# Decoder step: convolution block, multi-window cached attention and two MLPs

A Trainium2 kernel in Tile, and a series of changes to it. Each change is traced through the code, then its result is given.

The kernel keeps the residual `x` for 320 tokens in SBUF and multiplies by streamed weights, each split into a high and a low `F32R` part by `act` and `dve` from a `raw` ring that `sp` fills. In the attention phase the steps of every head and `wo_steps` are entered in `todo` with a position; `sorted(todo, key=lambda e: e[:2])` orders the entries by position and then by the order in which they were added. Head h has its nine projections at 36h to 36h + 35, its "k" pieces in the same span, and `side(h, t0)` with `t0 = 36 * (h + 1)`. Cached pieces pass through four `spread` slots as `fetch` on `sp`, `mult` on `pool` and `total` on `dve`, and `wo_steps` read the finished `oh` and `ol` from position 289 on. The framework derives the waits that the data needs from the order in which the code reads and writes each tile.

## The inputs

The reference program's inputs, by name, type and shape:

~~~text
x_prompt: float32 [1, 256, 2048]
x_sample: float32 [8, 8, 2048]
state_conv: float32 [1, 8, 30, 2048]
cache_kv_w128: float32 [1, 8, 128, 2, 8, 128]
cache_kv_w512: float32 [1, 8, 512, 2, 8, 128]
cache_kv_w2048: float32 [1, 8, 2048, 2, 8, 128]
norm_mix: float32 [2, 2048]
norm_mlp: float32 [2, 2048]
norm_final: float32 [2048]
conv_w_pw1: float32 [1, 2048, 4096]
conv_b_pw1: float32 [1, 4096]
conv_w_dw: float32 [1, 31, 2048]
conv_b_dw: float32 [1, 2048]
conv_ln_g: float32 [1, 2048]
conv_ln_b: float32 [1, 2048]
conv_w_pw2: float32 [1, 2048, 2048]
conv_b_pw2: float32 [1, 2048]
attn_w_qkv: float32 [1, 2048, 9216]
attn_w_o: float32 [1, 1024, 2048]
mlp_w1: float32 [2, 2048, 8192]
mlp_w2: float32 [2, 8192, 2048]
~~~

## The kernel

This version passes the check below. Parts that the changes do not touch are left out, as marked.

~~~python
from contextlib import ExitStack
import concourse.bass as bass
import concourse.tile as tile
from concourse import mybir
from concourse._compat import with_exitstack
import concourse._compat as _compat
def _warn_once_fixed(msg, *args, **kwargs):
    kwargs.pop("level", None)
    pass
_compat.warn_once_per_call_stack = _warn_once_fixed
_compat.log.warn_once_per_call_stack = _warn_once_fixed
try:
    import concourse.bass as _b
    _b.log.warn_once_per_call_stack = _warn_once_fixed
except Exception:
    pass
F32 = mybir.dt.float32
F32R = mybir.dt.float32r
BF = mybir.dt.bfloat16
AF = mybir.ActivationFunctionType
OP = mybir.AluOpType
AX = mybir.AxisListType
D = 2048
KB = D // 128
SEQ = 256
NB = 8
NS = 8
T = SEQ + NB * NS
H = 8
G = 3
CW = 31
HALO = CW - 1
SEG = HALO + 8
NSEG = T // 8
RMS_EPS = 1e-6
LN_EPS = 1e-5
NEG = -1e30
SCALE = 128 ** -0.5
WINDOWS = (128, 512, 2048)
DILATIONS = (1, 4, 16)
QKV_ORDER = ((0, 2), (2, 0), (2, 1), (2, 2), (1, 0), (1, 1), (1, 2), (0, 0), (0, 1))
NKEY = 768
NPE = 640
NNEW = 192
HA = 7
PE_FIRST = 2
V_MIX = (0, 16)
V_MLP = (32, 48)
V_FIN = 64
V_BPW1 = 80
V_BDW = 112
V_LNG = 128
V_LNB = 144
V_BPW2 = 160
V_N = 176
C_ID = 0
C_I2 = 128
C_SEL = 192
C_MN = 200
C_N = C_MN + NNEW
B_ID = 0
B_MS = 128
B_MP = B_MS + NPE
B_N = B_MP + 1152
CV_TAPS = {14: (11, 12), 15: (11, 12)}
@with_exitstack
def decoder_step(ctx: ExitStack, tc: tile.TileContext, I, O):
    nc = tc.nc
    pe, act, dve, pool, sp = nc.tensor, nc.scalar, nc.vector, nc.gpsimd, nc.sync
    consts = ctx.enter_context(tc.tile_pool(name="consts", bufs=1))
    rings = ctx.enter_context(tc.tile_pool(name="rings", bufs=3))
    small = ctx.enter_context(tc.tile_pool(name="small", bufs=2))
    big = ctx.enter_context(tc.tile_pool(name="big", bufs=1))
    tmps = [tc.tile_pool(name="tmp", bufs=2)]
    tmp = tmps[0].__enter__()
    psum = ctx.enter_context(tc.tile_pool(name="psum", bufs=3, space=bass.MemoryType.PSUM))
    x = consts.tile([128, KB, T], F32, name="x")
    vecs = consts.tile([128, V_N], F32, name="vecs")
    act.dma_start(vecs[:, :V_BPW1], I["vecs"][:, :V_BPW1])
    ones = consts.tile([128, 128], F32, name="ones")
    pool.memset(ones, 1.0)
    cst = consts.tile([128, C_N], F32, name="cst")
    ident = cst[:, C_ID:C_ID + 128]
    i2 = cst[:, C_I2:C_I2 + 64]
    sel = cst[:, C_SEL:C_SEL + 8]
    def vec(o):
        return vecs[:, o:o + 1]
    def mm_tile():
        return psum.tile([128, 512], F32, name="mm", bufs=3)
    def s_tile():
        return psum.tile([128, 512], F32, name="s", bufs=3)
    def o_tile():
        return psum.tile([128, 1024], F32, name="o", bufs=1)
    def load(src, units=16):
        raw = rings.tile([128, 2048], F32, name="raw", bufs=4)
        sp.dma_start(raw[:, :units * 128], src)
        return raw
    def split(raw, u0, units):
        n = units * 128
        wh = rings.tile([128, 1024], F32R, name="wh", bufs=4)
        wl = rings.tile([128, 1024], F32R, name="wl", bufs=4)
        r = raw[:, u0 * 128:u0 * 128 + n]
        act.activation(wh[:, :n], r, AF.Copy)
        dve.tensor_sub(wl[:, :n], r, wh[:, :n])
        return wh, wl
    class Chunk:
        def __init__(self, src, units=16):
            self.raw, self.units, self.parts = load(src, units), units, {}
        def part(self, p):
            if p not in self.parts:
                self.parts[p] = split(self.raw, 8 * p, min(8, self.units - 8 * p))
            return self.parts[p]
        def __getitem__(self, u):
            wh, wl = self.part(u // 8)
            c = (u % 8) * 128
            return wh[:, c:c + 128], wl[:, c:c + 128]
    def mm3(ps, w, xh, xl, start, stop):
        wh, wl = w
        pe.matmul(ps, wh, xh, start=start, stop=False)
        pe.matmul(ps, wh, xl, start=False, stop=False)
        pe.matmul(ps, wl, xh, start=False, stop=stop)
    def split_in(hi, lo, src, scale=None):
        if scale is None:
            act.activation(hi, src, AF.Copy)
            dve.tensor_sub(lo, src, hi)
        else:
            act.activation(hi, src, AF.Copy, scale=scale)
            dve.scalar_tensor_tensor(lo, src, scale, hi, op0=OP.mult, op1=OP.subtract)
    tiny = consts.tile([128, 2], F32, name="tiny")
    def rsqrt(out, v, after=None, temps=None):
        if after is not None:
            act.activation(tiny[:, 0:1], after, AF.Sqrt)
        s, y = temps or (tmp.tile([128, T], F32, name="q", bufs=2) for _ in range(2))
        act.activation(s, v, AF.Sqrt)
        if after is not None:
            act.activation(tiny[:, 1:2], s[:, :1], AF.Sigmoid)
        dve.reciprocal(y, s)
        dve.tensor_mul(s, y, y)
        dve.scalar_tensor_tensor(s, s, -0.5, v, op0=OP.mult, op1=OP.mult)
        dve.scalar_tensor_tensor(out, s, 1.5, y, op0=OP.add, op1=OP.mult)
    def tokens(acc, n, eps):
        ps = s_tile()
        rs = small.tile([128, 4, 4], F32, name="rs", bufs=1)
# ... lines 144 to 155 left out
        dg = tmp.tile([128, T], F32, name="q", bufs=2)
# ... lines 157 to 164 left out
    class Norm:
        def __init__(self, gain):
            self.gain = gain
            self.acc = small.tile([128, T], F32, name="acc", bufs=1)
            self.n = 0
        def add(self, kb, sq=None, eng=dve):
            if self.n == 0:
                act.activation(self.acc, x[:, kb], AF.Square)
            else:
                if sq is None:
                    sq = tmp.tile([128, T], F32, name="sq", bufs=2)
                act.activation(sq, x[:, kb], AF.Square)
                eng.tensor_add(self.acc, self.acc, sq)
            self.n += 1
        def split(self, kb, hi, lo):
            split_in(hi[:, kb], lo[:, kb], x[:, kb], vec(self.gain + kb))
        def finish(self, temps=None):
            ps = s_tile()
            pe.matmul(ps[:, :T], ones, self.acc, start=True, stop=True)
            v, *rest = temps or [tmp.tile([128, T], F32, name="sg", bufs=2)]
            dve.tensor_scalar(v, ps[:, :T], 1.0 / D, RMS_EPS, op0=OP.mult, op1=OP.add)
            self.r = small.tile([128, T], F32, name="r", bufs=1)
            rsqrt(self.r, v, temps=rest)
    def weave(a, b):
        i = j = 0
        while i < len(a) or j < len(b):
            if j * len(a) <= i * len(b) and j < len(b) or i == len(a):
                b[j]()
                j += 1
            else:
                a[i]()
                i += 1
    if True:
        xh = big.tile([128, KB, T], F32R, name="bh")
        xl = big.tile([128, KB, T], F32R, name="bl")
        ah = big.tile([128, KB, T], F32R, name="ah")
        al = big.tile([128, KB, T], F32R, name="al")
# ... lines 202 to 220 left out
        with tc.tile_pool(name="conv", bufs=1) as conv:
            w1 = {j: Chunk(I["pw1"][2 + j]) for j in (1, 0)}
            wdw = conv.tile([128, KB * CW], F32, name="wdw")
            sp.dma_start(wdw, I["wdw"])
            sts = {}
            def state(f):
                q = f // 4
                if q not in sts:
                    sts[q] = conv.tile([128, 4, NB * HALO], F32, name="st", bufs=2)
                    sp.dma_start(sts[q], I["st"][:, 4 * q:4 * q + 4])
                return sts[q][:, f % 4].rearrange("p (b r) -> p b r", b=NB)
            state(0)
            r0 = small.tile([128, T], F32, name="r", bufs=1)
            act.activation(r0, pr, AF.Copy)
            for kb in range(KB):
                t = conv.tile([128, T], F32, name="pacc", bufs=4)
# ... lines 237 to 239 left out
            d = big.tile([128, KB, T], F32, name="bh")
            stats = o_tile()
            gates = []
            negm = conv.tile([128, T], F32, name="negm")
            wbuf = big.tile([128, 3, NSEG, SEG], F32, name="bl")
            def glu_steps(f):
                box = {}
                def half(j, k):
                    def go():
                        if f == 0:
                            if k == 0:
                                box[j] = conv.tile([128, T], F32, name="pacc", bufs=4)
                                dve.tensor_mul(box[j], ps0[j], r0)
                            return
                        if f == 1 and k == 0:
                            box["w"] = w1[j]
                            box[j] = mm_tile()[:, :T]
                        elif k == 0:
                            box["w"] = Chunk(I["pw1"][2 * f + j])
                            box[j] = mm_tile()[:, :T]
                        for kt in range(8 * k, 8 * k + 8):
                            mm3(box[j], box["w"][kt], ah[:, kt], al[:, kt], kt == 0, kt == KB - 1)
                    return go
                def gate():
                    box["s"] = sg = tmp.tile([128, T], F32, name="sg", bufs=2)
                    gates.append(sg)
                    act.activation(sg, box[1], AF.Sigmoid, bias=vec(V_BPW1 + KB + f))
                def rest():
                    gl = conv.tile([128, HALO + T], F32, name="gl", bufs=2)
# ... lines 269 to 283 left out
            def dw(f, k):
                return wdw[:, f * CW + k:f * CW + k + 1]
            def seg(a):
                return a.rearrange("p (a b) -> p a b", b=8)
            def tap_steps(fs):
# ... lines 289 to 291 left out
                def win(f, k):
                    return wbuf[:, f % 3, :, k:k + 8]
                def begin():
                    for f in fs:
                        box[f] = s_tile()
                        box["p", f] = pa = conv.tile([128, T], F32, name="pacc", bufs=4)
                        act.activation(seg(pa), win(f, k_pool), AF.Identity, scale=dw(f, k_pool), bias=vec(V_BDW + f))
                        if n_pe:
                            box["pe"] = mm_tile()
                            pe_taps(0, PE_FIRST)
                def pe_taps(a, b):
                    for i in range(a, min(b, n_pe)):
                        f, = fs
                        dg = conv.tile([128, 128], F32, name="dg", bufs=8)
                        act.activation(dg, ident, AF.Copy, scale=dw(f, n_dve + i))
                        pe.matmul(seg(box["pe"][:, :T]), dg, win(f, n_dve + i), start=(i == 0), stop=(i == n_pe - 1))
                def pool_taps(i):
                    n = CW - k_pool - 1
                    for k in range(k_pool + 1 + n * i // n_dve, k_pool + 1 + n * (i + 1) // n_dve):
                        for f in fs:
                            pa = box["p", f]
                            pr_ = conv.tile([128, T], F32, name="prod", bufs=4)
                            act.activation(seg(pr_), win(f, k), AF.Copy, scale=dw(f, k))
                            pool.tensor_add(pa, pa, pr_)
                def tap(k):
                    def go():
                        n = max(0, n_pe - PE_FIRST)
                        pool_taps(k)
                        pe_taps(PE_FIRST + n * k // n_dve, PE_FIRST + n * (k + 1) // n_dve)
                        for f in fs:
                            a = seg(box[f][:, :T])
                            if k:
                                dve.scalar_tensor_tensor(a, win(f, k), dw(f, k), a, op0=OP.mult, op1=OP.add)
                            elif f < 2:
                                dve.tensor_scalar(a, win(f, k), dw(f, k), None, op0=OP.mult)
                            else:
                                dve.scalar_tensor_tensor(a, win(f, k), dw(f, k), seg(negm), op0=OP.mult, op1=OP.add)
                    return go
                def end():
                    for f in fs:
# ... lines 332 to 340 left out
                        sq = tmp.tile([128, T], F32, name="sq", bufs=2)
# ... lines 342 to 351 left out
        e1 = small.tile([128, T], F32, name="acc", bufs=1)
        v = tmp.tile([128, T], F32, name="sg", bufs=2)
        t = tmp.tile([128, T], F32, name="sq", bufs=2)
# ... lines 355 to 358 left out
        rstd = small.tile([128, T], F32, name="r", bufs=1)
        rsqrt(rstd, v, gates[-1][:, :1])
        dve.tensor_mul(e1, e1, rstd)
        tb = big.tile([128, KB, T], F32, name="bl")
        ps4 = [mm_tile()[:, :T] for _ in range(3)] + [s_tile()[:, :T]]
        def pw2a(q):
            if q < 0:
                return
            w = Chunk(I["pw2a"][q])
            for j in range(4):
                kt = 4 * q + j
                for ob in range(4):
                    mm3(ps4[ob], w[4 * j + ob], ah[:, kt], al[:, kt], kt == 0, kt == KB - 1)
        for kb in range(KB):
# ... lines 373 to 375 left out
            sg = tmp.tile([128, T], F32, name=("sg", "q", "sq")[kb % 3], bufs=2)
# ... lines 377 to 382 left out
        bh = big.tile([128, KB, T], F32R, name="bh")
        bl = big.tile([128, KB, T], F32R, name="bl")
        norm = Norm(V_MLP[0])
        def pw2_out(ob, ps):
            dve.scalar_tensor_tensor(x[:, ob], ps, vec(V_BPW2 + ob), x[:, ob], op0=OP.add, op1=OP.add)
            norm.split(ob, bh, bl)
            norm.add(ob)
# ... lines 390 to 392 left out
        for ob in range(4, KB):
# ... lines 394 to 397 left out
            pw2_out(ob, ps)
    def product(src, hi, lo):
        w = Chunk(src)
        ps = mm_tile()[:, :T]
        for kt in range(KB):
            mm3(ps, w[kt], hi[:, kt], lo[:, kt], kt == 0, kt == KB - 1)
        return ps
    def four(src, ps4, hi, lo, norm):
        for q in range(4):
            w = Chunk(src[q])
            for j in range(4):
                kt = 4 * q + j
                if kt == KB - 1:
                    norm.finish()
                for ob in range(4):
                    mm3(ps4[ob], w[4 * j + ob], hi[:, kt], lo[:, kt], kt == 0, kt == KB - 1)
    def mlp(layer, norm, done):
        hh = big.tile([128, KB, T], F32R, name="ah")
        hl = big.tile([128, KB, T], F32R, name="al")
        for hc in range(4):
            ps4 = []
            for ob in range(KB):
# ... lines 420 to 428 left out
                t = tmp.tile([128, T], F32, name="sg", bufs=2)
                q = tmp.tile([128, T], F32, name="q", bufs=2)
# ... lines 431 to 439 left out
    def done0(ob):
        nxt.split(ob, bh, bl)
        nxt.add(ob)
# ... lines 443 to 446 left out
    with tc.tile_pool(name="attn", bufs=1) as ap:
        oo = big.tile([128, 2, H, T], F32R, name="ah")
        oh, ol = oo[:, 0], oo[:, 1]
        zz = ap.tile([128, 2 * 1024 + 5 * 128], F32R, name="zz")
# ... lines 451 to 454 left out
        spread = big.tile([128, 5, 1024], F32, name="al")
        cb = ap.tile([128, B_N], BF, name="cb")
        pool.dma_start(cb, I["cb"])
        idb = cb[:, B_ID:B_ID + 128]
        B = {}
        def diag(g, c):
            z = zz[:, g * 1024 + c:g * 1024 + c + 1]
            return bass.AP(tensor=z.tensor, offset=z.offset, ap=[list(z.ap[0]), [136, 8], [1, 8]])
        class Stream:
            AHEAD = 3
            def __init__(self):
                self.todo, self.later = [], []
            def add(self, pe_, post=None, chunk=None, part=0):
                self.todo.append((pe_, post, chunk, part))
            def run(self):
# ... lines 470 to 478 left out
                def loads(upto):
                    nonlocal nload
                    while nload < min(upto, len(order)):
                        order[nload].load()
                        nload += 1
                for pe_, post, c, p in self.todo:
# ... lines 485 to 494 left out
                    pe_()
                    last, self.later = self.later, ([post] if post is not None else [])
                    for f in last:
                        f()
                for f in self.later:
                    f()
        class Late:
            def __init__(self, src, units=16):
                self.src, self.units, self.parts, self.raw = src, units, {}, None
                self.parts_n = -(-units // 8)
            def load(self):
                self.raw = load(self.src, self.units)
            def part(self, p):
                if p not in self.parts:
                    self.parts[p] = split(self.raw, 8 * p, min(8, self.units - 8 * p))
                return self.parts[p]
            def __getitem__(self, u):
                wh, wl = self.part(u // 8)
                c = (u % 8) * 128
                return wh[:, c:c + 128], wl[:, c:c + 128]
        def softmax_tail(S, m, rows):
            l = small.tile([128, 1], F32, name="l")
            act.activation(S, S, AF.Exp, bias=m[:rows], accum_out=l[:rows])
            dve.reciprocal(l[:rows], l[:rows])
            dve.tensor_scalar(S, S, l[:rows], None, op0=OP.mult)
        todo = []
        def add(pos, pe_, post=None, chunk=None, part=0):
            todo.append((pos, len(todo), (pe_, post, chunk, part)))
        E2 = {}
        slots = [0]
        def piece(kind, h, b, at):
            n = slots[0]
            slots[0] += 1
            t = spread[:, n % 4]
            def fetch():
                sp.dma_start(t, I[kind + "2"][h, b])
            def mult():
                wide = spread[:, 4]
                pool.partition_broadcast(wide, E2[kind, h, b // 4][32 * (b % 4):32 * (b % 4) + 1, :])
                pool.tensor_mul(t, t, wide)
            def total():
                if b == 0:
                    E2["sum", kind, h] = ap.tile([128, NB * NS], F32, name="t" + kind, bufs=2)
                dve.tensor_reduce(E2["sum", kind, h][:, 8 * b:8 * b + 8], t.rearrange("p (a c) -> p a c", a=8),
                                  axis=AX.X, op=OP.add)
            add(at - 2.9, None, fetch)
            add(at, None, mult)
            add(at + 4, None, total)
        def row(kind, h, half, src):
            r = E2[kind, h, half] = ap.tile([128, 1024], F32, name="R", bufs=2)
            for j in range(4):
                b = 4 * half + j
                sp.dma_start(r[32 * j:32 * j + 1, :], src[8 * b:8 * b + 8, :])
        def scores2(h, t0):
            def go():
                E2["qT", h] = ps = s_tile()
                pe.transpose(ps[:64, :128], B[h, 0, 2][:, SEQ:], ident)
            def post():
                q = ap.tile([64, 128], F32, name="qT")
                act.activation(q, E2["qT", h][:64, :128], AF.Copy)
                for half in range(2):
                    row("k", h, half, q)
            add(t0 + 6, go, post)
            for b in range(NB):
                piece("k", h, b, t0 + 8.2 + 1.75 * b)
        def side(h, t0):
            E = {}
            def step(pos, pe_, post=None, chunk=None, part=0):
                add(t0 + pos, pe_, post, chunk, part)
            def v_t(pos, g):
                def go():
                    if g == 0:
                        E["vn"] = ap.tile([128, 3, 3, 128], F32, name="vn")
                    v = B[h, 2, g]
                    E["vt", g] = ps = s_tile()
                    for kb in range(2):
                        pe.transpose(ps[:, kb * 128:kb * 128 + 128], v[:, kb * 128:kb * 128 + 128], ident)
                    pe.transpose(ps[:64, 256:384], v[:, SEQ:], ident)
                def post():
                    ps, vn = E["vt", g], E["vn"]
                    act.activation(vn[:, g, 0:2], ps[:, :256].rearrange("p (a b) -> p a b", a=2), AF.Copy)
                    act.activation(vn[:64, g, 2], ps[:64, 256:384], AF.Copy)
                step(pos, go, post)
            def q_fill():
                for g in range(2):
                    q = B[h, 0, g][:, SEQ:].rearrange("p (b s) -> p b s", b=NB)
                    act.activation(diag(g, 0), q, AF.Copy)
                    dve.tensor_sub(diag(g, 64), q, diag(g, 0))
            def new_s(pos):
                def go():
                    E["new"] = ps = s_tile()
                    for g in range(G):
                        pe.matmul(ps[:64, g * 64:g * 64 + 64], B[h, 0, g][:, SEQ:], B[h, 1, g][:, SEQ:], start=True,
                                  stop=True)
                def post():
                    E["S"] = S = ap.tile([64, NKEY + NNEW], F32, name="S")
                    E["m"] = small.tile([64, 8], F32, name="m")
                    dve.tensor_add(S[:, NKEY:], E["new"][:64, :NNEW], cst[:64, C_MN:C_MN + NNEW])
                    dve.tensor_reduce(E["m"][:, 0:1], S[:, NKEY:], axis=AX.X, op=OP.max)
                step(pos, go, post)
            def scores2_in(pos):
                def go():
                    E["s2"] = ps = s_tile()
                    pe.transpose(ps[:64, :128], E2["sum", "k", h], ident)
                def post():
                    act.activation(E["S"][:, NPE:NKEY], E["s2"][:64, :128], AF.Copy)
                    dve.tensor_reduce(E["m"][:, 3:4], E["s2"][:64, :128], axis=AX.X, op=OP.max)
                step(pos, go, post)
            def p_s(pos, i):
                n = 128 * (i + 1)
                off = B_MP + (0 if i == 0 else 384)
                gss = ((0, 1, 2),) if i == 0 else ((0, 1), (2,))
                def go():
                    if i == 1:
                        both = o_tile()
                    for gs in gss:
                        E["ps", i, gs] = ps = s_tile() if i == 0 else both[:, 512 * (gs[0] // 2):512 * (gs[0] // 2) + 512]
                        for a, g in enumerate(gs):
                            pe.matmul(ps[:, a * n:a * n + n], B[h, 0, g][:, i * 128:i * 128 + 128], B[h, 1, g][:, :n],
                                      start=True, stop=True)
                def post():
                    if i == 0:
                        sp_ = ap.tile([128, 1536], F32, name="Sp")
                        E["Sp"], E["ptp"] = sp_[:, :768], sp_[:, 768:].rearrange("p (a b) -> p a b", b=128)
                    S = E["Sp"]
                    done = 0
                    for gs in gss:
                        w = len(gs) * n
                        dve.tensor_add(S[:, done:done + w], E["ps", i, gs][:, :w], cb[:, off + done:off + done + w])
                        done += w
                    m = small.tile([128, 1], F32, name="mx")
                    dve.tensor_reduce(m, S[:, :3 * n], axis=AX.X, op=OP.max, negate=True)
                    softmax_tail(S[:, :3 * n], m, 128)
                step(pos, go, post)
            def p_t(pos, i, c0):
                def go():
                    E["pt", i, c0] = ps = s_tile()
                    for c in range(3):
                        pe.transpose(ps[:, c * 128:c * 128 + 128], E["Sp"][:, (c0 + c) * 128:(c0 + c + 1) * 128], ident)
                def post():
                    act.activation(E["ptp"][:, c0:c0 + 3], E["pt", i, c0][:, :384].rearrange("p (a b) -> p a b", a=3), AF.Copy)
                step(pos, go, post)
            def p_o(pos, i):
                n = i + 1
                def go():
                    E["po"] = ps = s_tile()
                    for c in range(3 * n):
                        g, kb = divmod(c, n)
                        pe.matmul(ps[:, :128], E["vn"][:, g, kb], E["ptp"][:, c], start=(c == 0), stop=(c == 3 * n - 1))
                def post():
                    cs = slice(i * 128, i * 128 + 128)
                    split_in(oh[:, h, cs], ol[:, h, cs], E["po"][:, :128])
                step(pos, go, post)
            C0 = {0: (0, 512), 2: (512, 128)}
            def qk(k, *pos):
                c = Late(I["k0"][h], 8) if k == 2 else Late(I["k1"][h, k])
                first, last = k in C0, k in (1, 2)
                c0, n = C0[k if first else 0]
                g = (1, 1, 0)[k]
                nb = 8 if k == 2 else 2
                def half(p):
                    b0 = 0 if k == 2 else (0 if first else 4) + 2 * p
                    done = last and (k == 2 or p == 1)
                    def go():
                        if first and p == 0:
                            E["qk"] = ps = s_tile()
                            pe.matmul(ps[:, :n], idb, cb[:, B_MS + c0:B_MS + c0 + n], start=True, stop=False)
                        ps = E["qk"]
                        wh, wl = c.part(p)
                        for j in range(nb):
                            pe.matmul(ps[:, :n], qpad[:, g, b0 + j], wh[:, j * n:j * n + n], start=False, stop=False)
                            pe.matmul(ps[:, :n], qpad[:, g, b0 + j], wl[:, j * n:j * n + n], start=False,
                                      stop=(done and j == nb - 1))
                        if done:
                            E["out", k] = ps
                    def post():
                        ps, S = E["out", k], E["S"]
                        act.activation(S[:, c0:c0 + n], ps[:64, :n], AF.Copy)
                        dve.tensor_add(S[:, c0:c0 + n], ps[64:128, :n], S[:, c0:c0 + n])
                        dve.tensor_reduce(E["m"][:, k:k + 1], S[:, c0:c0 + n], axis=AX.X, op=OP.max)
                    step(pos[p], go, post if done else None, c, p)
                for p in range(c.parts_n):
                    half(p)
            def s_soft():
                n = small.tile([64, 1], F32, name="mn")
                dve.tensor_reduce(n, E["m"][:, 0:4], axis=AX.X, op=OP.max, negate=True)
                softmax_tail(E["S"], n, 64)
            def s_t(pos, t0, n):
                def go():
                    E["st", t0] = ps = s_tile()
                    for t in range(n):
                        c = (t0 + t) * 128
                        pe.transpose(ps[:, t * 64:t * 64 + 64], E["S"][:, c:c + 128], ident[:64, :64])
                def post():
                    pv = E["st", t0][:, :n * 64].rearrange("p (t c) -> p t c", t=n)
                    act.activation(pt[:, t0:t0 + n, 0:64], pv, AF.Copy)
                    dve.tensor_sub(pt[:, t0:t0 + n, 64:128], pv, pt[:, t0:t0 + n, 0:64])
                step(pos, go, post)
            def n_t(pos):
                def go():
                    E["nt"] = ps = s_tile()
                    for g in range(G):
                        c = NKEY + g * 64
                        pe.transpose(ps[:64, g * 64:g * 64 + 64], E["S"][:, c:c + 64], ident[:64, :64])
                def post():
                    E["pn"] = pn = ap.tile([64, NNEW], F32, name="pn")
                    act.activation(pn, E["nt"][:64, :NNEW], AF.Copy)
                step(pos, go, post)
            def pv(pos, t):
                if t % 2 == 0:
                    E["v", t // 2] = Late(I["v"][h, t // 2]) if t < 4 else Late(I["v0"][h], 8)
                c = E["v", t // 2]
                def go():
                    if t == 0:
                        E["o"] = o_tile()
                    for wi, w in enumerate(c.part(t % 2)):
                        for a in range(2):
                            pe.matmul(E["o"][:, a * 512:a * 512 + 512], pt[:, t], w[:, a * 512:a * 512 + 512],
                                      start=(t == 0 and wi == 0), stop=(t == 4 and wi == 1))
                step(pos, go, None, c, t % 2)
            def s_red():
                om = ap.tile([128, NB, 128], F32, name="Sp")
                E["orr"] = ap.tile([128, 128], F32, name="orr")
                dve.tensor_tensor(om, E["o"].rearrange("p (b d) -> p b d", b=NB),
                                  sel[:, :, None].to_broadcast([128, NB, 128]), op=OP.mult)
                dve.tensor_reduce(E["orr"], om.rearrange("p b d -> p d b"), axis=AX.X, op=OP.add)
            def s_out(pos):
                def go():
                    E["so"] = ps = s_tile()
                    pe.matmul(ps[:, :64], E["orr"], i2, start=True, stop=False)
                    for g in range(G):
                        pe.matmul(ps[:, :64], E["vn"][:64, g, 2], E["pn"][:, g * 64:g * 64 + 64], start=False,
                                  stop=(g == G - 1))
                def post():
                    E["os"] = ap.tile([128, 64], F32, name="os")
                    dve.tensor_copy(E["os"], E["so"][:, :64])
                    if last:
                        s_end()
                step(pos, go, post)
            def s_end():
                dve.tensor_add(E["os"], E["os"], E2["sum", "v", h])
                split_in(oh[:, h, SEQ:], ol[:, h, SEQ:], E["os"])
            last = h == H - 1
            for g in range(G):
                v_t(.3 * g, g)
            step(.9, None, q_fill)
            new_s(1)
            scores2_in(1.3)
            p_s(1.6, 0)
            qk(0, 2.5, 3.5)
            qk(1, 4.6, 5.6)
            p_t(5, 0, 0)
            qk(2, 6.6)
            p_o(7.2, 0)
            p_s(8.2, 1)
            step(8.8, None, s_soft)
            p_t(12.3, 1, 0)
            p_t(12.6, 1, 3)
            s_t(13, 0, 5)
            n_t(13.3)
            p_o(15.5, 1)
            t2 = 12.2 if last else 22.4
            step(t2 - 3, None, lambda: row("v", h, 0, E["S"][:, NPE:NKEY]))
            step(t2 - 3 if last else t2 - .5, None, lambda: row("v", h, 1, E["S"][:, NPE:NKEY]))
            for b in range(NB):
                piece("v", h, b, t0 + t2 + (2 if last else 1.75) * b)
            for t in range(5):
                pv(17 + 2.2 * t, t)
            step(28, None, s_red)
            s_out(31.5)
            if not last:
                step(38.8, None, s_end)
        def qkv_steps(h):
            L = []
            for j in range(9):
                c = Late(I["qkv"][h, j])
                box = {}
                def quarter(q, c=c, j=j, box=box):
                    def go():
                        if q == 0:
                            box["ps"] = mm_tile()[:, :T]
                        for kt in range(4 * q, 4 * q + 4):
                            mm3(box["ps"], c[kt], bh[:, kt], bl[:, kt], kt == 0, kt == KB - 1)
                    def post():
                        r, g = QKV_ORDER[j]
                        ps = box["ps"]
                        if h == 0 and j == 0:
                            w3 = ap.tile([128, 3, T], F32, name="Sp")
                            norm.finish([w3[:, i] for i in range(3)])
                        t = ap.tile([128, T], F32, name=f"{'qkv'[r]}{g}", bufs=2 if j == 0 else 1)
                        if r == 0:
                            dve.scalar_tensor_tensor(t, ps, SCALE, norm.r, op0=OP.mult, op1=OP.mult)
                        else:
                            dve.tensor_mul(t, ps, norm.r)
                            sp.dma_start(O["kv"][h, r - 1, g], t)
                        B[h, r, g] = t
                    L.append((go, post if q == 3 else None, c, q // 2))
                for q in range(4):
                    quarter(q)
            return L
        def wo_steps():
            L = []
            for j in range(8):
                c = Late(I["woa"][j], 2 * HA)
                for a in range(2):
                    for q in range(2):
                        def go(j=j, a=a, c=c, q=q):
                            if q == 0:
                                B["wo", j, a] = mm_tile()[:, :T]
                            for k in range(4 * q, min(4 * q + 4, HA)):
                                mm3(B["wo", j, a], c[a * HA + k], oh[:, k], ol[:, k], k == 0, k == HA - 1)
                        def post(j=j, a=a):
                            ob = 2 * j + a
                            dve.tensor_add(x[:, ob], x[:, ob], B["wo", j, a])
                        L.append((go, post if q else None, c, (a * HA + (6 if q else 3)) // 8))
            return L
        norm2 = Norm(V_MLP[1])
        with tc.manual_schedule():
            for h in range(H + 1):
                for i, st in enumerate(qkv_steps(h) if h < H else wo_steps()):
                    add(36 * h + (i if h < H else 1 if i == 0 else 3.5 + .92 * (i - 1)), *st)
                if h < H:
                    scores2(h, 36 * h)
                if h:
                    side(h - 1, 36 * h)
            S = Stream()
            for _, _, st in sorted(todo, key=lambda e: e[:2]):
                S.add(*st)
            S.run()
        w = Chunk(I["wob"])
        for ob in range(KB):
            ps = mm_tile()[:, :T]
            mm3(ps, w[ob], oh[:, HA], ol[:, HA], True, True)
            dve.tensor_add(x[:, ob], x[:, ob], ps)
            norm2.split(ob, bh, bl)
            norm2.add(ob, ap.tile([128, T], F32, name=f"k{ob % 3}"), pool)
        norm = norm2
    nxt = Norm(V_FIN)
    tmp = ctx.enter_context(tc.tile_pool(name="tmp2", bufs=2))
    fin = []
    def done1(ob):
        if ob == 0:
            fin.append(big.tile([128, KB, T], F32, name="bh"))
        xg = fin[0]
        nxt.add(ob)
        act.activation(xg[:, ob], x[:, ob], AF.Copy, scale=vec(V_FIN + ob))
    mlp(1, norm, done1)
    pr = tokens(nxt.acc, D, RMS_EPS)
    xg = fin[0]
    r1 = small.tile([128, T], F32, name="r", bufs=1)
    act.activation(r1, pr, AF.Copy)
    for q in range(8):
        s2 = slice(2 * q, 2 * q + 2)
# ... lines 848 to 850 left out
def _masks():
# ... lines 852 to 858 left out
    mn = np.full((64, G, 64), NEG, np.float32)
    ms = np.full((128, NPE), NEG, np.float32)
    ms[64:] = 0
    mp = np.full((2, 128, G, 256), NEG, np.float32)
    for b in range(NB):
        for s in range(NS):
# ... lines 865 to 872 left out
        for g in range(G):
            for k in range(q + 1):
                if (q - k) % DILATIONS[g] == 0 and q - k <= WINDOWS[g]:
                    mp[q // 128, q % 128, g, k] = 0
    cst[:64, C_MN:] = mn.reshape(64, NNEW)
    cb = np.zeros((128, B_N), np.float32)
    cb[:64, B_ID:B_ID + 64] = np.eye(64)
    cb[:, B_MS:B_MS + NPE] = ms
    cb[:, B_MP:B_MP + 384] = mp[0][:, :, :128].reshape(128, 384)
    cb[:, B_MP + 384:] = mp[1].reshape(128, 768)
    return cst, cb.astype(ml_dtypes.bfloat16)
def _layout(i):
    import numpy as np
    c = np.ascontiguousarray
    def cols(v):
        return v.reshape(-1, 128).T
    def tiles(w):
        k, n = w.shape
        return w.reshape(k // 128, 128, n // 128, 128).transpose(2, 1, 0, 3)
    a = {}
    xs = np.concatenate([i["x_prompt"].reshape(SEQ, D), i["x_sample"].reshape(NB * NS, D)])
    a["xT"] = c(xs.reshape(T, KB, 128).transpose(2, 1, 0))
    wdw = i["conv_w_dw"][0].reshape(CW, KB, 128).transpose(2, 1, 0).reshape(128, KB * CW)
    a["vecs"] = c(np.concatenate(
        [cols(i["norm_mix"][0]), cols(i["norm_mix"][1]), cols(i["norm_mlp"][0]), cols(i["norm_mlp"][1]),
         cols(i["norm_final"]), cols(i["conv_b_pw1"][0]), cols(i["conv_b_dw"][0]), cols(i["conv_ln_g"][0]),
         cols(i["conv_ln_b"][0]), cols(i["conv_b_pw2"][0])], axis=1))
    a["wdw"] = c(wdw)
    a["st"] = c(i["state_conv"][0].reshape(NB, HALO, KB, 128).transpose(3, 2, 0, 1).reshape(128, KB, NB * HALO))
# ... lines 902 to 911 left out
        a[f"w2_{n}"] = c(i["mlp_w2"][n].reshape(4, KB, 128, KB, 128).transpose(0, 3, 2, 1, 4).reshape(4, KB, 128, 2048))
    w = i["attn_w_qkv"][0].reshape(KB, 128, G, 3, H, 128)
    a["qkv"] = c(w.transpose(4, 2, 3, 1, 0, 5)[:, [g for _, g in QKV_ORDER], [r for r, _ in QKV_ORDER]]
                 .reshape(H, 9, 128, 2048))
    w = i["attn_w_o"][0].reshape(H, 128, KB, 128)
    a["woa"] = c(w[:HA].reshape(HA, 128, 8, 2, 128).transpose(2, 1, 3, 0, 4).reshape(8, 128, 2 * HA * 128))
    a["wob"] = c(w[HA].reshape(128, 2048))
    k0 = i["cache_kv_w128"][0][:, :, 0]
    a["k0"] = c(k0.transpose(2, 3, 0, 1).reshape(H, 128, 1024))
    k1 = i["cache_kv_w512"][0][:, :, 0].reshape(2, 4, 512, H, 128)
    a["k1"] = c(k1.transpose(3, 0, 4, 1, 2).reshape(H, 2, 128, 2048))
    c2 = i["cache_kv_w2048"][0].reshape(NB, 128, 16, 2, H, 128)[:, :, :NS]
    a["k2"] = c(c2[:, :, :, 0].transpose(3, 0, 1, 2, 4).reshape(H, NB, 128, 1024))
# ... lines 925 to 928 left out
    a["v0"] = c(v0.reshape(H, 128, 1024))
    a["cst"], a["cb"] = _masks()
    return a
_OUT = {"y": (128, KB, T), "cp": (128, KB, HALO), "cs": (128, KB, NB * HALO), "kv": (H, 2, G, 128, T)}
def kernel(**inputs):
    import numpy as np
    import concourse.bacc as _bacc
    from concourse.bass_utils import run_bass_kernel_spmd as _run
    arrays = _layout({k: np.asarray(v) for k, v in inputs.items()})
    nc = _bacc.Bacc("TRN2", target_bir_lowering=False, num_devices=1, dynamic_dma_scratch_size=2048)
    I = {k: nc.dram_tensor(k, v.shape, mybir.dt.from_np(v.dtype), kind="ExternalInput").ap() for k, v in arrays.items()}
    O = {k: nc.dram_tensor("out_" + k, s, F32, kind="ExternalOutput").ap() for k, s in _OUT.items()}
# ... lines 941 to 955 left out
~~~

## The check

Each version is built for the chip and then run in the instruction-level simulator with its race detector on. The run must end, and the outputs must be finite and agree with the reference within bounds. A version can fail by a data race (a PSUM bank conflict among them), a semaphore race, a deadlock, NaN or inf, wrong values, a read of memory that it has not written, or a refusal by the build. The simulator fills memory that was never written with NaN and refuses most reads of bytes that still belong to an earlier tile. Tile gives a tile its slot at its first write; tiles of one tag take their slots in the order in which the code first writes them, while other ready work may be reordered; a deadlock over slots is found when the kernel is built.

## Change 1, to the kernel above

~~~diff
--- before.py
+++ after.py
@@ -763,7 +763,7 @@
             step(28, None, s_red)
             s_out(31.5)
             if not last:
-                step(38.8, None, s_end)
+                step(39.5, None, s_end)
         def qkv_steps(h):
             L = []
             for j in range(9):
~~~

The change moves the step that runs `s_end`, for every head but the last, from position 38.8 to 39.5 of its `side` schedule. Two things are to be checked: whether `E["os"]` and `E2["sum", "v", h]` still hold that head's values when `s_end` reads them, and whether `s_end` of head 6 writes `oh` and `ol` ahead of the `wo_steps` matmuls that read them.

For every head but the last, the "v" totals stand at 22.4 + 1.75b + 4, so b = 7 lies at 38.65, and `s_out(31.5)` has written `E["os"]` by then. At 39.5 `s_end` follows both. "os" has one slot, which the next head takes at 36 + 31.5 = 67.5. The "tv" sums have `bufs=2`, so head h loses its slot only to head h + 2, at 72 + 12.2 + 4 = 88.2 at the earliest. Both operands are complete and still held.

Head 6 has `t0 = 252`, which puts `s_end` at 291.5. In `wo_steps`, i = 0 at 289 reads k = 0 to 3, and i = 1 at 288 + 3.5 = 291.5 reads k = 4 to 6. The tie falls to `len(todo)`: `side(6, 252)` was entered in trip h = 7 and `wo_steps` in trip h = 8, so `s_end` stands first. No entry lies between 290.8 and 291.5, so nothing else changes place there. Heads 0 to 5 finish by 216 + 39.5 = 255.5, well before 289.

Verdict: it passes the check.

Result: the version passed the check.

## Change 2, to the kernel above

~~~diff
--- before.py
+++ after.py
@@ -539,7 +539,7 @@
                                   axis=AX.X, op=OP.add)
             add(at - 2.9, None, fetch)
             add(at, None, mult)
-            add(at + 4, None, total)
+            add(at + 4.5, None, total)
         def row(kind, h, half, src):
             r = E2[kind, h, half] = ap.tile([128, 1024], F32, name="R", bufs=2)
             for j in range(4):
@@ -552,11 +552,12 @@
             def post():
                 q = ap.tile([64, 128], F32, name="qT")
                 act.activation(q, E2["qT", h][:64, :128], AF.Copy)
-                for half in range(2):
-                    row("k", h, half, q)
+                E2["q", h] = q
+                row("k", h, 0, q)
             add(t0 + 6, go, post)
+            add(t0 + 12, None, lambda: row("k", h, 1, E2["q", h]))
             for b in range(NB):
-                piece("k", h, b, t0 + 8.2 + 1.75 * b)
+                piece("k", h, b, t0 + 9 + 2.2 * b)
         def side(h, t0):
             E = {}
             def step(pos, pe_, post=None, chunk=None, part=0):
~~~

The change schedules `total` 4.5 after `mult`, spaces the "k" pieces from 9 by 2.2, and issues the second "k" `row` in a step at `t0 + 12`. Two things are to be checked: whether each `spread` slot is reduced by `total` before the next `fetch` into it, and whether every `R` tile has had its last `mult` before a later `row` needs its slot.

"k" piece 4 uses `spread` slot 0: `mult` at 9 + 8.8 = 17.8, `total` at 22.3. The "v" `fetch` for b = 0 enters slot 0 at 22.4 - 2.9 = 19.5. The code therefore overwrites the products before they are summed, and that "k" sum takes cached values instead. This raises nothing by itself; only the final comparison would see it.

`R` has two slots. The first "v" `row`, at 19.4, follows the `mult` of b = 3 at 15.6. The second, at 21.9, waits for the `mult` of b = 7 at 24.4, whose `fetch` at 21.5 is already ahead of it on `sp`. That is a wait, not a loss.

The break lies in the "v" sums. `total` for b = 7 now stands at 22.4 + 12.25 + 4.5 = 39.15, while `s_end` stays at 38.8. `dve.tensor_add(E["os"], E["os"], E2["sum", "v", h])` reads all 64 columns when only b = 0 to 6, columns 0 to 55, are written. Head 0 meets this at 74.8, so the run stops on unwritten columns 56 to 63 before any values are compared.

Verdict: it reads memory that it has not written, or goes out of bounds.

Result: the version read memory that it had not written, or went out of bounds.

~~~text
RuntimeError: Attempt to read data for sbuf tensor tv_13973 (id: 1547) accessed memory that's partially uninitialized
~~~

## Change 3, to the kernel above

~~~diff
--- before.py
+++ after.py
@@ -737,33 +737,33 @@
             last = h == H - 1
             for g in range(G):
                 v_t(.3 * g, g)
-            step(.9, None, q_fill)
-            new_s(1)
-            scores2_in(1.3)
-            p_s(1.6, 0)
-            qk(0, 2.5, 3.5)
-            qk(1, 4.6, 5.6)
-            p_t(5, 0, 0)
-            qk(2, 6.6)
-            p_o(7.2, 0)
-            p_s(8.2, 1)
-            step(8.8, None, s_soft)
-            p_t(12.3, 1, 0)
-            p_t(12.6, 1, 3)
-            s_t(13, 0, 5)
-            n_t(13.3)
-            p_o(15.5, 1)
-            t2 = 12.2 if last else 22.4
-            step(t2 - 3, None, lambda: row("v", h, 0, E["S"][:, NPE:NKEY]))
-            step(t2 - 3 if last else t2 - .5, None, lambda: row("v", h, 1, E["S"][:, NPE:NKEY]))
+            step(1.2, None, q_fill)
+            new_s(2.4)
+            scores2_in(2.7)
+            p_s(3, 0)
+            qk(0, 3.2, 4.2)
+            qk(1, 5.2, 6.2)
+            p_t(6.4, 0, 0)
+            qk(2, 7.2)
+            p_o(8.6, 0)
+            p_s(9.2, 1)
+            step(9.8, None, s_soft)
+            p_t(13.6, 1, 0)
+            p_t(13.9, 1, 3)
+            s_t(14.6, 0, 5)
+            n_t(14.9)
+            p_o(17, 1)
+            t2, dt = (13.5, 2.1) if last else (26.6, 2.2)
+            step(11.5 if last else 22, None, lambda: row("v", h, 0, E["S"][:, NPE:NKEY]))
+            step(11.5 if last else 30, None, lambda: row("v", h, 1, E["S"][:, NPE:NKEY]))
             for b in range(NB):
-                piece("v", h, b, t0 + t2 + (2 if last else 1.75) * b)
+                piece("v", h, b, t0 + t2 + dt * b)
             for t in range(5):
-                pv(17 + 2.2 * t, t)
-            step(28, None, s_red)
-            s_out(31.5)
+                pv(18 + 2.2 * t, t)
+            step(28.3, None, s_red)
+            s_out(33.2)
             if not last:
-                step(38.8, None, s_end)
+                step(48.5, None, s_end)
         def qkv_steps(h):
             L = []
             for j in range(9):
~~~

The change gives the `side` steps new positions, including the "v" rows and pieces, `pv`, `s_red`, `s_out` and `s_end`, which goes to 48.5. Two things are to be checked: whether the `R` slots that the next head's "k" rows take are past their last `mult`, and whether `s_end` of head 6 writes `oh` and `ol` before `wo_steps` reads them.

The "v" `mult` steps stand at 26.6 + 2.2b: b = 3 at 33.2 and b = 7 at 42. The next "k" rows belong to `add(t0 + 6, go, post)`, 36 + 6 = 42 on this scale. They are issued in its `post`, which is called only after a following `pe_()`, and the `mult` has the earlier index in `todo`. With `bufs=2` the two "k" rows take the slots of the two "v" rows, and both have had their last `mult`.

Head 6 has `t0 = 252`, so its `s_end` stands at 252 + 48.5 = 300.5. That is the only writer of `oh[:, 6, SEQ:]` and `ol[:, 6, SEQ:]`. The `wo_steps` entry i = 1 stands at 288 + 3.5 = 291.5 and, with `HA = 7`, multiplies by `oh[:, k]` for k = 4, 5, 6 over all 320 columns.

The matmul for k = 6 is thus coded 9 positions before the write, and a write coded later cannot be waited for. `oo` took the single `ah` slot of `big` that `hh` in `mlp` held, so columns 256 to 319 of head 6 still carry the earlier tile's bytes, and the read is refused. A chip would multiply those stale values into `x`.

Verdict: it reads memory that it has not written, or goes out of bounds.

Result: the version read memory that it had not written, or went out of bounds.

~~~text
RuntimeError: Attempt to read data for sbuf tensor ah_12621 (id: 1387) accessed memory that's potentially conflicting with
  - ah_4525 (line 415, id: 598)
~~~

## Change 4, to the kernel above

This one passes the check and is taken as given; a later change starts from it.

~~~diff
--- before.py
+++ after.py
@@ -1,6 +1,7 @@
 from contextlib import ExitStack
 import concourse.bass as bass
 import concourse.tile as tile
+from concourse import library_config
 from concourse import mybir
 from concourse._compat import with_exitstack
 import concourse._compat as _compat
@@ -77,6 +78,7 @@
     x = consts.tile([128, KB, T], F32, name="x")
     vecs = consts.tile([128, V_N], F32, name="vecs")
     act.dma_start(vecs[:, :V_BPW1], I["vecs"][:, :V_BPW1])
+    pool.load_library(library_config.all_libraries[10])
     ones = consts.tile([128, 128], F32, name="ones")
     pool.memset(ones, 1.0)
     cst = consts.tile([128, C_N], F32, name="cst")
~~~

## Change 5, to the kernel above

~~~diff
--- before.py
+++ after.py
@@ -807,7 +807,7 @@
                             ob = 2 * j + a
                             dve.tensor_add(x[:, ob], x[:, ob], B["wo", j, a])
                         L.append((go, post if q else None, c, (a * HA + (6 if q else 3)) // 8))
-            return L
+            return L[0:5:2] + L[1:6:2] + L[6:]
         norm2 = Norm(V_MLP[1])
         with tc.manual_schedule():
             for h in range(H + 1):
~~~

The change reorders the first six `wo_steps` entries so that the first halves of three output blocks precede their second halves. Two things are to be checked: whether the `mm` ring can hold three open `B["wo", j, a]` accumulations together, and whether the `wh` and `wl` slots of each part stay available until its last matmul while later parts are split.

The first six entries now run as (j, a, q) = (0,0,0), (0,1,0), (1,0,0), (0,0,1), (0,1,1), (1,0,1). Three `mm_tile()` calls are open together, and `mm` has `bufs=3`; head 7's last projection ended at 287. The fourth tile is asked for at 296.1, after the entry at 293.34 has closed the first and its `post` has added it to `x`. Each tile is 512 fp32, one bank, and a `start=True` clears bits only in its own bank (the Trainium skill, "PSUM — Partial Sum Buffer"), so the open sums do not disturb one another.

Unit `a * HA + k` puts k = 0 of a = 1, unit 7, in part 0. Chunk 0 therefore needs part 0 until 293.34 and part 1 until 294.26; chunk 1 needs part 0 until 296.1. Beside them `qk` of head 7 uses one part each at 290.5, 291.5, 292.6, 293.6 and 294.6. The most at once is at 292.6: three plus one, the 4 slots of `wh` and `wl`. Slots come from a free pool: the parts for 292.42, 292.6 and 293.6 take those that `qk` frees at 290.5, 291.5 and 292.6, so every waiting split is freed by a matmul earlier on `pe` than the one it feeds.

Verdict: it passes the check.

Result: the version passed the check.

## Change 6, on top of change 4

~~~diff
--- before.py
+++ after.py
@@ -514,11 +514,11 @@
                 wh, wl = self.part(u // 8)
                 c = (u % 8) * 128
                 return wh[:, c:c + 128], wl[:, c:c + 128]
-        def softmax_tail(S, m, rows):
+        def softmax_tail(S, src, m, rows):
             l = small.tile([128, 1], F32, name="l")
-            act.activation(S, S, AF.Exp, bias=m[:rows], accum_out=l[:rows])
+            act.activation(S, src, AF.Exp, bias=m[:rows], accum_out=l[:rows])
             dve.reciprocal(l[:rows], l[:rows])
-            dve.tensor_scalar(S, S, l[:rows], None, op0=OP.mult)
+            act.activation(S, S, AF.Copy, scale=l[:rows])
         todo = []
         def add(pos, pe_, post=None, chunk=None, part=0):
             todo.append((pos, len(todo), (pe_, post, chunk, part)))
@@ -541,7 +541,7 @@
                                   axis=AX.X, op=OP.add)
             add(at - 2.9, None, fetch)
             add(at, None, mult)
-            add(at + 4, None, total)
+            add(at + 4.5, None, total)
         def row(kind, h, half, src):
             r = E2[kind, h, half] = ap.tile([128, 1024], F32, name="R", bufs=2)
             for j in range(4):
@@ -554,11 +554,12 @@
             def post():
                 q = ap.tile([64, 128], F32, name="qT")
                 act.activation(q, E2["qT", h][:64, :128], AF.Copy)
-                for half in range(2):
-                    row("k", h, half, q)
+                E2["q", h] = q
+                row("k", h, 0, q)
             add(t0 + 6, go, post)
+            add(t0 + 12, None, lambda: row("k", h, 1, E2["q", h]))
             for b in range(NB):
-                piece("k", h, b, t0 + 8.2 + 1.75 * b)
+                piece("k", h, b, t0 + 9 + 2.2 * b)
         def side(h, t0):
             E = {}
             def step(pos, pe_, post=None, chunk=None, part=0):
@@ -607,26 +608,20 @@
                 off = B_MP + (0 if i == 0 else 384)
                 gss = ((0, 1, 2),) if i == 0 else ((0, 1), (2,))
                 def go():
-                    if i == 1:
-                        both = o_tile()
+                    E["ps", i] = both = o_tile() if i else s_tile()
                     for gs in gss:
-                        E["ps", i, gs] = ps = s_tile() if i == 0 else both[:, 512 * (gs[0] // 2):512 * (gs[0] // 2) + 512]
-                        for a, g in enumerate(gs):
-                            pe.matmul(ps[:, a * n:a * n + n], B[h, 0, g][:, i * 128:i * 128 + 128], B[h, 1, g][:, :n],
-                                      start=True, stop=True)
+                        c, w = gs[0] * n, len(gs) * n
+                        pe.matmul(both[:, c:c + w], idb, cb[:, off + c:off + c + w], start=True, stop=False)
+                        for g in gs:
+                            pe.matmul(both[:, g * n:g * n + n], B[h, 0, g][:, i * 128:i * 128 + 128],
+                                      B[h, 1, g][:, :n], start=False, stop=(g == gs[-1]))
                 def post():
                     if i == 0:
                         sp_ = ap.tile([128, 1536], F32, name="Sp")
                         E["Sp"], E["ptp"] = sp_[:, :768], sp_[:, 768:].rearrange("p (a b) -> p a b", b=128)
-                    S = E["Sp"]
-                    done = 0
-                    for gs in gss:
-                        w = len(gs) * n
-                        dve.tensor_add(S[:, done:done + w], E["ps", i, gs][:, :w], cb[:, off + done:off + done + w])
-                        done += w
                     m = small.tile([128, 1], F32, name="mx")
-                    dve.tensor_reduce(m, S[:, :3 * n], axis=AX.X, op=OP.max, negate=True)
-                    softmax_tail(S[:, :3 * n], m, 128)
+                    dve.tensor_reduce(m, E["ps", i][:, :3 * n], axis=AX.X, op=OP.max, negate=True)
+                    softmax_tail(E["Sp"][:, :3 * n], E["ps", i][:, :3 * n], m, 128)
                 step(pos, go, post)
             def p_t(pos, i, c0):
                 def go():
@@ -680,7 +675,7 @@
             def s_soft():
                 n = small.tile([64, 1], F32, name="mn")
                 dve.tensor_reduce(n, E["m"][:, 0:4], axis=AX.X, op=OP.max, negate=True)
-                softmax_tail(E["S"], n, 64)
+                softmax_tail(E["S"], E["S"], n, 64)
             def s_t(pos, t0, n):
                 def go():
                     E["st", t0] = ps = s_tile()
@@ -739,33 +734,33 @@
             last = h == H - 1
             for g in range(G):
                 v_t(.3 * g, g)
-            step(.9, None, q_fill)
-            new_s(1)
-            scores2_in(1.3)
-            p_s(1.6, 0)
-            qk(0, 2.5, 3.5)
-            qk(1, 4.6, 5.6)
-            p_t(5, 0, 0)
-            qk(2, 6.6)
-            p_o(7.2, 0)
-            p_s(8.2, 1)
-            step(8.8, None, s_soft)
-            p_t(12.3, 1, 0)
-            p_t(12.6, 1, 3)
-            s_t(13, 0, 5)
-            n_t(13.3)
-            p_o(15.5, 1)
-            t2 = 12.2 if last else 22.4
-            step(t2 - 3, None, lambda: row("v", h, 0, E["S"][:, NPE:NKEY]))
-            step(t2 - 3 if last else t2 - .5, None, lambda: row("v", h, 1, E["S"][:, NPE:NKEY]))
+            step(1.2, None, q_fill)
+            new_s(2.4)
+            scores2_in(2.7)
+            p_s(3, 0)
+            qk(0, 3.2, 4.2)
+            qk(1, 5.2, 6.2)
+            p_t(6.4, 0, 0)
+            qk(2, 7.2)
+            p_o(8.6, 0)
+            p_s(9.2, 1)
+            step(9.8, None, s_soft)
+            p_t(13.6, 1, 0)
+            p_t(13.9, 1, 3)
+            s_t(14.6, 0, 5)
+            n_t(14.9)
+            p_o(17, 1)
+            t2, dt = (13.5, 2.1) if last else (26.6, 2.2)
+            step(11.5 if last else 22, None, lambda: row("v", h, 0, E["S"][:, NPE:NKEY]))
+            step(11.5 if last else 30, None, lambda: row("v", h, 1, E["S"][:, NPE:NKEY]))
             for b in range(NB):
-                piece("v", h, b, t0 + t2 + (2 if last else 1.75) * b)
+                piece("v", h, b, t0 + t2 + dt * b)
             for t in range(5):
-                pv(17 + 2.2 * t, t)
-            step(28, None, s_red)
-            s_out(31.5)
+                pv(18 + 2.2 * t, t)
+            step(28.3, None, s_red)
+            s_out(33.2)
             if not last:
-                step(38.8, None, s_end)
+                step(48.5, None, s_end)
         def qkv_steps(h):
             L = []
             for j in range(9):
@@ -878,7 +873,7 @@
                     mp[q // 128, q % 128, g, k] = 0
     cst[:64, C_MN:] = mn.reshape(64, NNEW)
     cb = np.zeros((128, B_N), np.float32)
-    cb[:64, B_ID:B_ID + 64] = np.eye(64)
+    cb[:, B_ID:B_ID + 128] = np.eye(128)
     cb[:, B_MS:B_MS + NPE] = ms
     cb[:, B_MP:B_MP + 384] = mp[0][:, :, :128].reshape(128, 384)
     cb[:, B_MP + 384:] = mp[1].reshape(128, 768)
~~~

The change adds the prompt mask by an `idb` matmul in PSUM, has `softmax_tail` read a separate source and scale on `act`, and moves many attention steps. Two things are to be checked: whether the mask and score matmuls accumulate correctly in each bank of `E["ps", i]`, and whether `s_end` of head 6 writes `oh` and `ol` before `wo_steps` reads them.

For i = 0, `s_tile()` holds 3 x 128 = 384 columns in one bank. For i = 1, `o_tile()` spans two banks: groups 0 and 1 fill columns 0 to 511, group 2 columns 512 to 767. Each bank gets one mask matmul with `start=True` over all the columns used, then score matmuls with `start=False`. The first overwrites and sets the bits, and the rest add (the Trainium skill, "PSUM — Partial Sum Buffer"). `np.eye(128)` carries the mask to all 128 rows, and `ms[64:] = 0` keeps the `qk` mask zero in the upper half. The sums are right.

`s_end` of head 6 now stands at 252 + 48.5 = 300.5. Its operands are ready, the last "v" `total` being at 26.6 + 15.4 + 4.5 = 46.5. But `HA = 7` is unchanged, so `wo_steps` entry i = 1, at 288 + 3.5 = 291.5, reads `oh[:, 6]` and `ol[:, 6]` over all 320 columns.

Columns 256 to 319 have no earlier writer. `oo` reuses the one `ah` slot that `hh` held, so the k = 6 matmul reads bytes still belonging to the MLP's tile and is refused. A chip would add stale products to `x`.

Verdict: it reads memory that it has not written, or goes out of bounds.

Result: the version read memory that it had not written, or went out of bounds.

~~~text
RuntimeError: Attempt to read data for sbuf tensor ah_12622 (id: 1387) accessed memory that's potentially conflicting with
  - ah_4526 (line 417, id: 598)
~~~
